# A change to a kernel

A Trainium2 kernel in raw Bass. Each change is traced through the code before it is run; then its result is given, and at the end why.

## The inputs

From the reference program:

~~~python
D_MODEL = 2048
BATCH = 1
SEQ = 256
DEPTH = 2
N_MIXERS = 2
POOL_WINDOWS = (2, 4, 8, 16)
N_POOL_GROUPS = 4
POOL_GROUP_DIM = D_MODEL // N_POOL_GROUPS
ATTN_PATTERNS = ((128, 1), (512, 4), (2048, 16))
N_ATTN_GROUPS = 3
HEAD_DIM = 128
N_SLOTS = 8
GROUP_WIDTH = N_SLOTS * HEAD_DIM
QKV_WIDTH = 3 * N_ATTN_GROUPS * GROUP_WIDTH
BLOCK = 128
N_TOTAL_HEADS = N_ATTN_GROUPS * N_SLOTS
D_FF = 4 * D_MODEL
LN_EPS = 1e-5
DEEPNORM_ALPHA = (2 * DEPTH) ** 0.25
DEEPNORM_BETA = (8 * DEPTH) ** -0.25
N_POOL_LAYERS = (DEPTH + 1) // 2
N_ATTN_LAYERS = DEPTH // 2
DEPTH_2 = 1
MIX_WIDTH = D_MODEL
SSM_WIDTH = MIX_WIDTH // 2
SSM_GROUP = 16
SSM_GROUPS = SSM_WIDTH // SSM_GROUP
SSM_STATE = 64
DT_MIN = 1e-3
DT_MAX = 1e-1
QK_NOPE_DIM = 128
QK_ROPE_DIM = 64
V_HEAD_DIM = 128
MLA_WIDTH = MIX_WIDTH - SSM_WIDTH
MLA_HEADS = MLA_WIDTH // V_HEAD_DIM
Q_LORA_RANK = D_MODEL // 4
KV_LORA_RANK = D_MODEL // 8
ROPE_THETA = 10000.0
Q_BLOCK = 128
CONV_WIDTH = 3
RMS_EPS = 1e-6
def setup_inputs(seed=0):
    out = dict(first_inputs(seed))
    for name, value in second_inputs(seed + 1).items():
        if name != "x":
            out[name + "_2"] = value
    return out
def setup_inputs(seed=0):
    import zlib
    import numpy as np
    out = dict(_drawn_inputs(seed))
    spreads = {}
    factors = {'attn_norm_w_2': 3.322,
     'ssm_lambda_re_2': 200.0,
     'ssm_lambda_im_2': 32.088,
     'ssm_log_dt_2': 35.856,
     'ssm_b_re_2': 44.576,
     'ssm_b_im_2': 45.088,
     'ssm_c_re_2': 44.448,
     'ssm_c_im_2': 44.68,
     'ssm_b_glu_2': 3.357}
    for name, (base, spread) in spreads.items():
        noise = np.random.default_rng([zlib.crc32(name.encode()), seed]).standard_normal(out[name].shape)
        drawn = base * np.exp(spread * noise) if base else spread * noise
        out[name] = __import__('jax').numpy.asarray(drawn.astype(out[name].dtype))
    for name, factor in factors.items():
        out[name] = (out[name] * factor).astype(out[name].dtype)
    return out
~~~

## The kernel

This version passes the check below. Parts that the changes do not touch are left out, as marked.

~~~python
from contextlib import ExitStack
import concourse.bass as bass
from concourse import mybir
F32 = mybir.dt.float32
F32R = mybir.dt.float32r
I32 = mybir.dt.int32
ALU = mybir.AluOpType
ACT = mybir.ActivationFunctionType
AX = mybir.AxisListType
P = 128
T = 256
D = 2048
# ... lines 13 to 69 left out
LO0, _l = {}, 0
for _name, _n in (("mix0", 4), ("mlp0", 4), ("mix1", 4), ("attn2", 4), ("q", 1), ("kv", 1), ("mla", 2), ("ffn2", 4)):
    LO0[_name] = _l
# ... lines 73 to 117 left out
def build(nc, x_t, x_rows, gain_rows, weights, ssm_compact, ssm_skip, features, consts, dist_table, ssm_lam, positions, out):
    with ExitStack() as ctx:
# ... lines 120 to 209 left out
        q_tmp = at("q_tmp", 12, [P, 4, T])
        kv_tmp = at("kv_tmp", 18, [P, 2, T])
        y_mix = at("y_mix", 24, [P, 8, T])
        m_prob_buf = at("m_prob_buf", 58, [P, 384])
        m_turned_buf = at("m_turned_buf", 59.5, [P, 384])
        k_rope = at("k_rope", 61, [ROPE, T])
        rope_a = at("rope_a", 62, [ROPE, T])
        mla_out = at("mla_out", 50, [P, 8, T])
        gelu_tmp = at("gelu_tmp", 65, [P, 8, T])
        gelu_hi = at("gelu_hi", 73, [P, 8, T], F32R)
        gelu_lo = at("gelu_lo", 81, [P, 8, T], F32R)
        gate_out = at("gate_out", 32, [P, 8, T])
        ssm_tmp = at("ssm_tmp", 40, [P, 8, T])
        ssm_hi = at("ssm_hi", 65, [P, 8, T], F32R)
        ssm_lo = at("ssm_lo", 32, [P, 8, T], F32R)
        mla_tmp = at("mla_tmp", 40, [P, 8, T])
        mla_hi = at("mla_hi", 0, [P, 8, T], F32R)
        mla_lo = at("mla_lo", 8, [P, 8, T], F32R)
        ps = ctx.enter_context(nc.psum_tensor("ps", [P, 8, 512], F32))
        drive_dram = nc.dram_tensor("drive_tables", (PAIRS, P, 2 * P), F32, kind="Internal").ap()
        read_dram = nc.dram_tensor("read_tables", (PAIRS, P, 3 * P), F32, kind="Internal").ap()
        def half(bank, h):
            return ps[:, bank, h * T:(h + 1) * T]
        def block_ps(b):
            return ps[:, 2 * b:2 * b + 2, :].rearrange("p b (h t) -> p (b h) t", t=T)
        def wait_used(eng, q, s=SLOTS - 1):
            eng.wait_ge(chunk_used, q * SLOTS + (SLOTS + s + 1))
        def up_quad(q0, g, per):
            return q0 if isinstance(g, int) and g == 0 else g * per + (q0 - 1)
        def m_buf(slot, a, b):
            return m_io[:, slot % 2, a:b, :].rearrange("p a t -> p (a t)")
        def fcol(name, i):
            return feat[:, bass.ds(FEAT[name] + i, 1)]
        def ccol(name, a=0, n=None, rows=P):
            n = dict(CONSTS)[name] - a if n is None else n
            return const[0:rows, CONST[name] + a:CONST[name] + a + n]
        landed = [sem(f"landed{i}") for i in range(SLOTS)]
        hi_ready, lo_ready, chunk_used = sem("hi_ready"), sem("lo_ready"), sem("chunk_used")
        x_landed = [sem(f"x_landed{i}") for i in range(4)]
        table_landed, lam_landed, out_landed = sem("table_landed"), sem("lam_landed"), sem("out_landed")
        ones_ready = sem("ones_ready")
        x_hi_ready, x_lo_ready, resid_landed, resid_ready = sem("x_hi_ready"), sem("x_lo_ready"), sem("resid_landed"), sem("resid_ready")
        tail_done, tok_var, tok_std, tok_xc, tok_turned, tok_y, x_scaled, row_used = (
            sem(n) for n in ("tail_done", "tok_var", "tok_std", "tok_xc", "tok_turned", "tok_y", "x_scaled", "row_used"))
        rows_landed = {n: sem("rows_landed_" + n) for n in ("mix0", "mlp0", "mix1", "mlp1", "final")}
        rows_biased, rows_squared, first_rstd = sem("rows_biased"), sem("rows_squared"), sem("first_rstd")
        block_free = sem("block_free")
        down_free = sem("down_free")
        tile_summed = sem("tile_summed")
        hidden_ready, hidden_hi, hidden_lo = sem("hidden_ready"), sem("hidden_hi"), sem("hidden_lo")
        conv_start, conv_done, sig_ready = sem("conv_start"), sem("conv_done"), sem("sig_ready")
        pad_ready, summed, pooled, pooled_hi, pooled_lo = (sem(n) for n in ("pad_ready", "summed", "pooled", "pooled_hi", "pooled_lo"))
        y_hi, y_lo, powers_ready = sem("y_hi"), sem("y_lo"), sem("powers_ready")
        norm_sq, norm_var, norm_std, norm_y, norm_hi, norm_lo = (
            sem(n) for n in ("norm_sq", "norm_var", "norm_std", "norm_y", "norm_hi", "norm_lo"))
        qk_summed, v_ready = sem("qk_summed"), sem("v_ready")
        scores_done, shift_ready, exp_done, prob_ready = sem("scores_done"), sem("shift_ready"), sem("exp_done"), sem("prob_ready")
        turned, turned_copied, head_done, head_hi, head_lo = (sem(n) for n in ("turned", "turned_copied", "head_done", "head_hi", "head_lo"))
        compact_landed, skip_landed, job_ready, job_turned, job_lags, job_copied, lags_copied, inner_ready, tables_stored, inner_stored = (
            sem(n) for n in ("compact_landed", "skip_landed", "job_ready", "job_turned", "job_lags", "job_copied", "lags_copied",
                             "inner_ready", "tables_stored", "inner_stored"))
        drive_landed = [sem(f"drive_landed{i}") for i in range(3)]
        read_landed, fill_free = sem("read_landed"), sem("fill_free")
        angles_ready, trig_ready, table_ready = sem("angles_ready"), sem("trig_ready"), sem("table_ready")
        drive_done, state_copied, scan_done, scan_rest_done, y_done, y_ready = (
            sem(n) for n in ("drive_done", "state_copied", "scan_done", "scan_rest_done", "y_done", "y_ready"))
        ssm_sq, ssm_var, ssm_root, ssm_high, ssm_low, y_other = (sem(n) for n in ("ssm_sq", "ssm_var", "ssm_root", "ssm_high", "ssm_low", "y_other"))
        gelu_sq, gelu_arg, gelu_sig, gelu_ready, gelu_hi_ready, gelu_lo_ready, glu_sig, gated = (
            sem(n) for n in ("gelu_sq", "gelu_arg", "gelu_sig", "gelu_ready", "gelu_hi_ready", "gelu_lo_ready", "glu_sig", "gated"))
        m_q, m_q_copied, m_kv_copied, rope_done, rope_ready, m_score, m_shift, m_exp, m_prob, m_turned, m_pt, m_out, m_out_copied = (
            sem(n) for n in ("m_q", "m_q_copied", "m_kv_copied", "rope_done", "rope_ready", "m_score", "m_shift", "m_exp", "m_prob",
                             "m_turned", "m_pt", "m_out", "m_out_copied"))
        act_steps, dve_steps, pool_steps = sem("act_steps"), sem("dve_steps"), sem("pool_steps")
        source = {"q": [(block_free, 2 + BLOCK["proj"] + 3)], "kv": [(block_free, 2 + BLOCK["proj"] + 4)],
                  "mla": [(m_out_copied, 4 * p + 4) for p in range(2)]}
        def norm_tmp(name):
            return {"q": q_tmp, "kv": kv_tmp, "mla": mla_tmp}[name][:]
        def norm_ps(name):
            return half({"q": 0, "kv": 1, "mla": 4}[name], 0)
        def down_ps(nb):
# ... lines 290 to 296 stand in the diff
            return a[:, tt, 512 * nb:512 * nb + 512]
        block = ctx.enter_context(nc.Block())
        def scan_view(pairs):
            return state[:, :, pairs, ROUND:].rearrange("p r s (j b) -> p r s j b", b=8)
        def scan_hop(eng, step, tmp, pairs, n, prev, cur, level, m):
            a, b = (tmp[:, i, 0:2 * n * m].rearrange("p (r s b) -> p r s b", r=2, s=n) for i in range(2))
            re = hop[:, level, 0:1, pairs].unsqueeze(3).to_broadcast([P, 2, n, m])
            cross = hop[:, level, 1:3, pairs].unsqueeze(3).to_broadcast([P, 2, n, m])
            step(eng.tensor_tensor(a, prev, re, ALU.mult))
            step(eng.tensor_tensor(b, prev[:, ::-1], cross, ALU.mult))
            step.settle()
            step(eng.tensor_tensor(a, a, b, ALU.add))
            step.settle()
            step(eng.tensor_tensor(cur, cur, a, ALU.add))
            step.settle()
        def scan_steps(eng, step, tmp, first, n, j0, j1):
            pairs = slice(first, first + n)
            sv = scan_view(pairs)
            for j in range(j0, j1):
                scan_hop(eng, step, tmp, pairs, n, sv[:, :, :, j - 1], sv[:, :, :, j], 0, 8)
        def scan_levels(eng, step, tmp, first, n):
            pairs = slice(first, first + n)
            ends = scan_view(pairs)[:, :, :, ROUND - 1]
            for level in range(3):
                d = 1 << level
                scan_hop(eng, step, tmp, pairs, n, ends[:, :, :, 0:8 - d], ends[:, :, :, d:8], 1 + level, 8 - d)
        def scan_carry(eng, step, tmp, first, n):
            m, pairs = ROUND - 1, slice(first, first + n)
            sv, shape = scan_view(pairs), [P, n, m, m]
            fa, fb = (tmp[:, i, 0:n * m * m].rearrange("p (s j b) -> p s j b", j=m, b=m) for i in range(2))
            for r, (pa, pb, o) in enumerate(((pow_re, pow_im, ALU.subtract), (pow_im, pow_re, ALU.add))):
                tgt = sv[:, r, :, 0:m, 1:8]
                step(eng.tensor_tensor(fa, pa[:, pairs, 0:m].unsqueeze(3).to_broadcast(shape),
                                       sv[:, 0, :, m, 0:m].unsqueeze(2).to_broadcast(shape), ALU.mult))
                step(eng.tensor_tensor(fb, pb[:, pairs, 0:m].unsqueeze(3).to_broadcast(shape),
                                       sv[:, 1, :, m, 0:m].unsqueeze(2).to_broadcast(shape), ALU.mult))
                step.settle()
                step(eng.tensor_tensor(tgt, tgt, fa, ALU.add))
                step.settle()
                step(eng.tensor_tensor(tgt, tgt, fb, o))
                step.settle()
        def scan_shift(eng, step, first, n):
            pairs = slice(first, first + n)
            step(eng.memset(state[:, :, pairs, 0:1], 0.0))
            step(eng.tensor_copy(state[:, :, pairs, 1:8], state[:, :, pairs, 8 * ROUND:8 * ROUND + 7]))
            step.settle()
        def times(eng, step, tmp, re, nim, re0, nim0, f_re, f_im, f_nim):
            for out_, fa, fb in ((re, f_re, f_im), (nim, f_nim, f_re)):
                step(eng.tensor_tensor(out_, re0, fa, ALU.mult))
                step(eng.tensor_tensor(tmp, nim0, fb, ALU.mult))
                step.settle()
                step(eng.tensor_tensor(out_, out_, tmp, ALU.add))
                step.settle()
        def copy_y(op, hf, n, rest):
            a, k = n // 4, n % 4
            banks, tiles = (slice(4, 6), slice(0, 4)) if hf == 0 else (slice(6, 7), slice(4, 6)) if rest else (slice(7, 8), slice(6, 8))
            src = ps[32 * k:32 * k + 32, banks, :].rearrange("p n (c a x) -> p (n c) a x", c=2, a=4)[:, :, a].rearrange(
                "p c (j b) -> p c j b", j=ROUND)
            dst = y_mix[32 * a:32 * a + 32, tiles, :].rearrange("p c (b j k) -> p c k j b", j=ROUND, k=STEP)[:, :, k]
            return op(dst, src, *rest)
        @block.sync
        def _(sp):
            def load(q, s, width=CW):
                sp.wait_ge(lo_ready, q * SLOTS + (s + 1))
                sp.dma_start(raw[:, s, 0:width],
                             weights[bass.ds(q * SLOTS + s, 1), :, 0:width].rearrange("a p c -> p (a c)")).then_inc(landed[s], 16)
            xv = x_t.rearrange("(n p) t -> p n t", p=P)
            for p in range(4):
                sp.dma_start(x_in[:, 4 * p:4 * p + 4, :], xv[:, 4 * p:4 * p + 4, :]).then_inc(x_landed[p], 16)
            def load_quads(q0, q1, widths=(CW,) * 4):
                with sp.Fori(q0, q1) as q:
                    for s in range(SLOTS):
                        load(q, s, widths[s])
            def load_attn(i0, i1):
                for i in range(i0, i1):
                    for s in range(SLOTS):
                        load(QUAD["attn"] + i, s, ATTN_WIDTHS[i % 3][s])
            def load_row(name):
                sp.dma_start(row[name][:], gain_rows[ROWS[name]].partition_broadcast(P)).then_inc(rows_landed[name[:-2]], 16)
            load_quads(0, QUAD["mlp0"] + 2)
# ... lines 377 to 406 left out
            sp.wait_ge(norm_lo, LO0["attn2"] + 4)
# ... lines 408 to 420 left out
            sp.wait_ge(norm_lo, LO0["ffn2"] + 4)
# ... lines 422 to 431 left out
        def _(act):
# ... lines 433 to 446 left out
            def norm_squares(name, src):
                act.wait_ge(norm_lo, LO0[name])
# ... lines 449 to 453 left out
            def norm_root(name):
                k = NORM[name]
                act.wait_ge(norm_lo, LO0[name])
# ... lines 457 to 469 left out
            def x_piece(name, y, p):
                n = 4 * TURNED[name] + p + 1
                gain, g0, bias, b0 = GAIN[name]
                if LO0[name] + p >= 2:
                    act.wait_ge(norm_lo, LO0[name] + max(0, p - 1))
# ... lines 475 to 874 left out
        def _(dve):
# ... lines 876 to 887 left out
            def norm(name, gain, src, dst_hi, dst_lo):
# ... lines 889 to 895 left out
                def lo(p):
                    dve.wait_ge(norm_hi, LO0[name] + p + 1)
                    a = slice(p * w, p * w + w)
                    dve.tensor_tensor(dst_lo[:, a, :], y[:, a, :], dst_hi[:, a, :].bitcast(F32), ALU.subtract).then_inc(norm_lo, 1)
# ... lines 900 to 945 left out
            def x_low(name, y, p):
                dve.wait_ge(norm_hi, LO0[name] + p + 1)
                a = slice(4 * p, 4 * p + 4)
                dve.tensor_tensor(xlo[:, a, :], y[:, p % 2], xhi[:, a, :].bitcast(F32), ALU.subtract).then_inc(norm_lo, 1)
# ... lines 950 to 1305 left out
            def rope(n, dst):
# ... lines 1307 to 1311 left out
                dve.tensor_tensor(dst, dst, rope_a[:], ALU.add).then_inc(rope_ready, 1)
            def rope_head(h):
                rope(h + 1, m_buf(h, 4, 5)[0:ROPE, :])
            def softmax_in(h):
                dve.wait_ge(m_score, h + 1)
                step(dve.tensor_tensor(m_prob_buf[:, 0:384], ps[:, 2, 0:384], ccol("causal"), ALU.add))
                step.settle()
                step(dve.tensor_reduce(m_max[:, 0:1], m_prob_buf[:, 0:128], AX.X, ALU.max))
                step(dve.tensor_reduce(m_max[:, 1:2], m_prob_buf[:, 128:384], AX.X, ALU.max))
                step.settle()
                dve.tensor_scalar(m_max[:], m_max[:], -MLA_SCALE, None, ALU.mult).then_inc(m_shift, 1)
            def softmax_out(h):
                dve.wait_ge(m_exp, h + 1)
                step(dve.reciprocal(m_den[:], m_den[:]))
                step.settle()
                dve.tensor_scalar(m_prob_buf[:, 0:128], m_prob_buf[:, 0:128], m_den[:, 0:1], None, ALU.mult)
                dve.tensor_scalar(m_prob_buf[:, 128:384], m_prob_buf[:, 128:384], m_den[:, 1:2], None, ALU.mult).then_inc(m_prob, 1)
            def gelu_in(hf):
                k = 2.0 * (2.0 / 3.141592653589793) ** 0.5
                t = gelu_tmp[:, 4 * hf:4 * hf + 4, :]
                dve.wait_ge(gelu_sq, hf + 1)
                step(dve.tensor_scalar(t, t, 0.044715 * k, k, ALU.mult, ALU.add))
                step.settle()
                dve.tensor_tensor(t, t, y_mix[:, 4 * hf:4 * hf + 4, :], ALU.mult).then_inc(gelu_arg, 1)
            def gelu_out(hf):
                u = y_mix[:, 4 * hf:4 * hf + 4, :]
                dve.wait_ge(gelu_sig, hf + 1)
                dve.tensor_tensor(u, u, gelu_tmp[:, 4 * hf:4 * hf + 4, :], ALU.mult).then_inc(gelu_ready, 1)
            def gelu_low(hf):
                u = y_mix[:, 4 * hf:4 * hf + 4, :]
                dve.wait_ge(gelu_hi_ready, hf + 1)
                dve.tensor_tensor(gelu_lo[:, 4 * hf:4 * hf + 4, :], u, gelu_hi[:, 4 * hf:4 * hf + 4, :].bitcast(F32),
                                  ALU.subtract).then_inc(gelu_lo_ready, 1)
            def gate_y(i):
                a = slice(2 * i, 2 * i + 2)
                dve.wait_ge(glu_sig, i + 1)
                dve.sem_inc(fill_free, 1)
                dve.tensor_tensor(y_mix[:, a, :], y_mix[:, a, :], gate_out[:, a, :], ALU.mult).then_inc(gated, 1)
            def gated_low(i):
                dve.wait_ge(ssm_high, i + 1)
                for k in range(2 * i, 2 * i + 2):
                    ins = dve.scalar_tensor_tensor(out=ssm_lo[:, k, :], in0=y_mix[:, k, :], scalar=fcol("ssm_out_norm_w_2", k),
                                                   in1=ssm_hi[:, k, :].bitcast(F32), op0=ALU.mult, op1=ALU.subtract)
                ins.then_inc(ssm_low, 1)
            def ssm_scale():
                dve.wait_ge(ssm_root, 1)
                step(dve.reciprocal(ssm_rstd[:], ssm_std[:]))
                step.settle()
            def add_ssm(nb):
                wait_used(dve, *PLACE["out_ssm", 2 * nb + 1])
                for tt in range(2):
                    r = row_block(resid, tt, nb)
                    ins = dve.scalar_tensor_tensor(out=r, in0=ps[:, fill_bank("out_ssm", nb) + tt, :], scalar=ssm_rstd[:, tt:tt + 1], in1=r,
                                                   op0=ALU.mult, op1=ALU.add)
                ins.then_inc(fill_free, 1)
            lo_mixer(4, 8)
            lo_mixer(8, 10)
            dve.wait_ge(powers_ready, 1)
            dve.wait_ge(state_copied, 3)
            steps_of(0, 1, 4)
            lo_mixer(10, 11)
            steps_of(0, 4, 7)
            lo_mixer(11, 12)
            steps_of(0, 7, 8)
            scan_levels(dve, step, scan_tmp, 0, SCAN_DVE)
            lo_mixer(12, 13)
            close_scan(0)
            lo_mixer(13, 14)
            dve.wait_ge(state_copied, 7)
            steps_of(1, 1, 3)
            lo_mixer(14, 15)
            steps_of(1, 3, 6)
            lo_mixer(15, 16)
            steps_of(1, 6, 8)
            lo_mixer(16, 17)
            scan_levels(dve, step, scan_tmp, 16, SCAN_DVE)
            close_scan(1)
            lo_mixer(17, 19)
            norm("q", "mla_q_norm_w_2", mix_in[:, 0:4, :], cq_hi, cq_lo)
            norm("kv", "mla_kv_norm_w_2", mix_in[:, 4:6, :], ckv_hi, ckv_lo)
            dve.wait_ge(trig_ready, 4)
            rope(0, k_rope[:])
            dve.wait_ge(y_done, 2)
            for n in range(16):
                ins = copy_y(dve.tensor_copy, 1, n, ())
            ins.then_inc(y_other, 1)
            rope_head(0)
            gelu_in(0)
            softmax_in(0)
            rope_head(1)
            softmax_out(0)
            gelu_in(1)
            for hf in range(2):
                gelu_out(hf)
            for hf in range(2):
                gelu_low(hf)
            lo_mixer(19, 20)
            for h in range(1, N_HEADS):
                softmax_in(h)
                if h < N_HEADS - 1:
                    rope_head(h + 1)
                softmax_out(h)
                if 2 <= h <= 5:
                    gate_y(h - 2)
                lo_mixer(2 * h + 18, 2 * h + 20)
                if 2 <= h <= 5:
                    gated_low(h - 2)
                if h == 6:
                    ssm_scale()
                    add_ssm(0)
            lo_mixer(34, 35)
            add_ssm(1)
            norm("mla", "mla_out_norm_w_2", mla_out, mla_hi, mla_lo)
            for nb in range(2, 4):
                lo_mixer(31 + 2 * nb, 33 + 2 * nb)
                add_ssm(nb)
            for nb in range(2):
                lo_mixer(39 + 2 * nb, 41 + 2 * nb)
                wait_used(dve, *PLACE["out_mla", 2 * nb + 1])
                n = FILL["out_mla", nb] + 1
                add_block(nb, fill_bank("out_mla", nb), fill_free, 1, n)
            last = [(nb, (b, b + 1), PLACE["out_mla", 2 * nb + 1], TAIL["out_mla"] + nb - 1)
                    for nb, b in ((2, fill_bank("out_mla", 2)), (3, fill_bank("out_mla", 3)))]
            tail("ffn2", last, fill_free, FILL["out_mla", 2], y_rms, QUAD["ffn"], lo_at=1, none=True)
            q0, h0, n = QUAD["ffn"], HIDDEN["ffn"], FF2 // HID
            def conv_rest(g, half_):
                dve.wait_ge(conv_start, g * 2 + (half_ + 1))
                for lag, tap in ((1, 1), (2, 0)):
                    for nt in range(4):
                        i = g * 4 + (half_ * (FF2 // P) + nt)
                        o = conv[:, 4 * half_ + nt, lag:T]
                        ins = dve.scalar_tensor_tensor(out=o, in0=up_sum[:, half_, nt, 0:T - lag],
                                                       scalar=fcol("ffn_conv_w_2", i + tap * (2 * FF2 // P)), in1=o,
                                                       op0=ALU.mult, op1=ALU.add)
                        if lag == 1:
                            step(ins)
                    if lag == 1:
                        step.settle()
                ins.then_inc(conv_done, 1)
                dve.wait_ge(conv_done, g * 2 + (half_ + 1))
            def group(g, q, q_up, adds, last=False):
                gate_sum, value_sum = up_sum[:, 0], up_sum[:, 1]
                conv_rest(g, 0)
                sum_tile(value_sum, q_up, 0, 0)
                lo1(q, 0)
                dve.wait_ge(sig_ready, g + 1)
                if not (isinstance(g, int) and g == 0):
                    dve.wait_ge(hidden_lo, g + h0)
                step(dve.tensor_tensor(hid[:], conv[:, 0:4, :], gate_sig[:], ALU.mult))
                for s in range(1, SLOTS):
                    sum_tile(value_sum, q_up, s, s)
                    lo1(q, s)
                conv_rest(g, 1)
                def value():
                    step.settle()
                    dve.tensor_tensor(hid[:], hid[:], conv[:, 4:8, :], ALU.mult).then_inc(hidden_ready, 1)
                def split(hi, lo):
                    dve.wait_ge(hidden_hi, g + (h0 + 1))
                    dve.tensor_tensor(lo[:], hid[:], hi[:].bitcast(F32), ALU.subtract).then_inc(hidden_lo, 1)
                if last:
                    value()
                for s in range(SLOTS):
                    if adds:
                        add_down(q, s)
                    else:
                        sum_tile(gate_sum, q, s, s)
                    lo1(q + 1, s)
                    if s == 0:
                        split(end_hi, end_lo) if last else value()
# ... lines 1481 to 1608 left out
        def _(pe):
# ... lines 1610 to 1648 left out
            def wide_first(name, q, free):
                pe.wait_ge(block_free, free)
                banks = FIRST_BANKS[name]
                for p in range(4):
                    ks = range(4 * p, 4 * p + 4)
                    pe.wait_ge(norm_hi, LO0[name] + p + 1)
# ... lines 1655 to 1661 left out
                    pe.wait_ge(norm_lo, LO0[name] + p + 1)
# ... lines 1663 to 1712 left out
            def block_first(name, q, free):
                pe.wait_ge(block_free, free)
                b = TURNED_IN[name][0]
                for p in range(4):
                    ks = range(4 * p, 4 * p + 4)
                    pe.wait_ge(norm_hi, LO0[name] + p + 1)
# ... lines 1719 to 1725 left out
                    pe.wait_ge(norm_lo, LO0[name] + p + 1)
# ... lines 1727 to 1827 left out
            def v_part(h, j):
                q = QUAD["attn"] + 3 * h
                if h == 0:
                    pe.wait_ge(norm_hi, LO0["mlp0"] + j + 1)
# ... lines 1832 to 1842 left out
                if h == 0:
                    pe.wait_ge(norm_lo, LO0["mlp0"] + j + 1)
# ... lines 1845 to 1963 left out
                    pe.wait_ge(block_free, n0 + i // 4 + 1)
                q, s = PLACE["proj", i]
                quad_tile(q, i // 4 % 2, i % 4, s, 1)
            block_first("attn2", QUAD["mixer"], n0 + 1)
            for i in range(4, 6):
                proj_tile(i)
            drive(0)
            drive(1)
            for i in range(6, 10):
                proj_tile(i)
            drive(2)
            drive(3)
            for i in range(10, 13):
                proj_tile(i)
            read_out(0)
            for i in range(13, 15):
                proj_tile(i)
            norm("q", mix_in)
            norm("kv", mix_in)
            rope(mix_in[:, 6, :], 3)
            read_out(1)
            def project_q(h):
                q, s = PLACE["mla", h]
                chunk(q, s)
                for j in range(2):
                    ins = tile(half(0, j), s, j * ROPE, 192, 4, cq_hi, cq_lo)
                ins.then_inc(m_q, 1)
            def project_kv(h):
                s = PLACE["mla", h][1]
                tile(half(1, 0), s, 768, 256, 2, ckv_hi, ckv_lo)
                for tt in range(2):
                    o = ps[:, 1, T + tt * HD:T + (tt + 1) * HD]
                    for k in range(2):
                        c, t = slice(768 + k * 256 + P, 768 + k * 256 + 256), slice(tt * P, tt * P + P)
                        pe.matmul(o, ckv_hi[:, k, t], whi[:, s, c], start=k == 0, stop=False)
                        pe.matmul(o, ckv_hi[:, k, t], wlo[:, s, c], start=False, stop=False)
                        ins = pe.matmul(o, ckv_lo[:, k, t], whi[:, s, c], start=False, stop=k == 1)
                ins.then_inc(chunk_used, 1)
            def rope_q(h):
                pe.wait_ge(m_q_copied, h + 1)
                rope(m_buf(h, 1, 2))
            def mla_scores(h):
                pe.wait_ge(m_kv_copied, h + 1)
                pe.wait_ge(rope_ready, h + 2)
                q, k, turned_q = m_buf(h, 0, 1), m_buf(h, 2, 3), m_buf(h, 4, 5)
                for qt in range(2):
                    o = ps[:, 2, 128 * qt:128 + 256 * qt]
                    t, keys = slice(qt * P, qt * P + P), slice(0, P + P * qt)
                    pe.matmul(o, q[:, t], k[:, keys], start=True, stop=False)
                    ins = pe.matmul(o, turned_q[0:ROPE, t], k_rope[:, keys], start=False, stop=True)
                ins.then_inc(m_score, 1)
            def mla_turn(h):
                pe.wait_ge(m_prob, h + 1)
                for b in range(3):
                    ins = pe.transpose(ps[:, 3, b * P:(b + 1) * P], m_prob_buf[:, b * P:(b + 1) * P], ccol("ident"))
                ins.then_inc(m_turned, 1)
            def mla_mix(h):
                pe.wait_ge(m_pt, h + 1)
                pt, v = m_turned_buf, m_buf(h, 3, 4)
                pe.matmul(ps[:, 4, 0:128], v[:, 0:HD], pt[:, 0:128], start=True, stop=True)
                pe.matmul(ps[:, 4, 128:256], v[:, 0:HD], pt[:, 128:256], start=True, stop=False)
                pe.matmul(ps[:, 4, 128:256], v[:, HD:2 * HD], pt[:, 256:384], start=False, stop=True).then_inc(m_out, 1)
            def fill_glu(i, j):
                n = FILL["glu", i]
                q, s = PLACE["glu", i]
                if j == 0:
                    if i == 0:
                        pe.wait_ge(y_ready, 2)
                        pe.wait_ge(y_other, 1)
                    if n >= 2:
                        pe.wait_ge(fill_free, n - 1)
                    chunk(q, s)
                ins = tile(half(6 + n % 2, j), s, j * P, 256, 8, gelu_hi, gelu_lo, (gelu_lo_ready, 0) if i + j == 0 else None)
                if j:
                    ins.then_inc(chunk_used, 1)
            def out_rows_tile(kind, i, tt):
                hi, lo = (ssm_hi, ssm_lo) if kind == "out_ssm" else (mla_hi, mla_lo)
                k0 = 4 * (i % 2)
                return rows_tile(ps[:, fill_bank(kind, i // 2) + tt, :], PLACE[kind, i][1], tt, range(k0, k0 + 4), hi, lo, i % 2 == 0, i % 2 == 1)
            def out_ready(kind, i):
# ... lines 2044 to 2050 stand in the diff
                    pe.wait_ge(norm_lo, LO0["mla"] + i + 1)
            def out_fill(kind, i, tt):
                if tt == 0:
                    out_ready(kind, i)
                ins = out_rows_tile(kind, i, tt)
                if tt:
                    ins.then_inc(chunk_used, 1)
            def fill(h, part):
                if 1 <= h <= 4:
                    fill_glu(h - 1, part)
                elif h >= 5:
                    out_fill("out_ssm", h - 5, part)
            def ssm_squares():
                pe.wait_ge(ssm_sq, 4)
                pe.wait_ge(rope_ready, N_HEADS + 1)
                for tt in range(2):
# ... lines 2067 to 2075 stand in the diff
            project_q(1)
            for h in range(N_HEADS):
                mla_scores(h)
                if h < N_HEADS - 1:
                    rope_q(h + 1)
                    project_kv(h + 1)
                if h < N_HEADS - 2:
                    project_q(h + 2)
                    mla_turn(h)
                    fill(h, 0)
                    mla_mix(h)
                    fill(h, 1)
                elif h == N_HEADS - 2:
                    fill(h, 0)
                    ssm_squares()
                    mla_turn(h)
                    fill(h, 1)
                    mla_mix(h)
                else:
                    fill(h, 0)
                    fill(h, 1)
                    mla_turn(h)
                    out_fill("out_ssm", 3, 0)
                    mla_mix(h)
            out_fill("out_ssm", 3, 1)
            out_fill("out_ssm", 4, 0)
            out_fill("out_ssm", 4, 1)
            norm("mla", mla_out)
            for i in range(5, 8):
                for tt in range(2):
                    out_fill("out_ssm", i, tt)
            for i in range(4):
                for tt in range(2):
                    out_fill("out_mla", i, tt)
            for tt in range(2):
                for i in range(4, 8):
                    if tt == 0:
                        out_ready("out_mla", i)
                    ins = out_rows_tile("out_mla", i, tt)
                    if tt:
                        ins.then_inc(chunk_used, 2 if i == 7 else 1)
                    elif i % 2:
                        ins.then_inc(tail_done, 1)
            turn_x("ffn2", xn, fill_free, FILL["out_mla", 2] + 4, 1)
            q0, b0, h0, n = QUAD["ffn"], BLOCK["ffn"], HIDDEN["ffn"], FF2 // HID
            w0 = WIDE["ffn"]
            def up(g, quad):
                for i in range(2):
                    wide_block(quad + i, g * 8 + (w0 + 4 * i - 3))
            wide_first("ffn2", q0, b0 + 1)
            wide_block(q0 + 1, w0 + 1)
            with pe.Fori(0, n - 1) as g:
                up(g + 1, g * 3 + (q0 + 2))
                down(g * 3 + (q0 + 4), g * 8 + UNITS["ffn"], g + (h0 + 1))
            down_last(q0 + 3 * n - 1, UNITS["ffn"] + 8 * (n - 1), h0 + n, end_hi, end_lo)
def shape_constants():
    import numpy as np
    t = np.zeros((P, N_CONST), np.float32)
    def put(name, a):
        t[:a.shape[0], CONST[name]:CONST[name] + a.shape[1]] = a
    put("ident", np.eye(P))
    far = 1e37
    dist = np.zeros((P, 3 * 384), np.float32)
    lag = np.arange(T)[:, None] - np.arange(T)[None, :]
    for g, (window, dil) in enumerate(((128, 1), (512, 4), (2048, 16))):
        ok = (lag >= 0) & (lag <= window) & (lag % dil == 0)
        d = np.where(ok, lag, far)
        dist[:, 384 * g:384 * g + 128] = d[:P, :P]
        dist[:, 384 * g + 128:384 * g + 384] = d[P:, :]
    c = np.where(lag >= 0, 0.0, -far)
    put("causal", np.concatenate([c[:P, :P], c[P:, :]], axis=1))
    n = N_GROUPS * N_HEADS
    put("slope", np.broadcast_to(-np.exp2(-8.0 * np.arange(1, n + 1) / n) / ATTN_SCALE, (P, n)))
    sel, rot, h = np.zeros((P, ROPE)), np.zeros((P, ROPE)), ROPE // 2
    for i in range(ROPE):
        sel[ROPE + i, i] = 1.0
    for i in range(h):
        rot[ROPE + h + i, i] = -1.0
        rot[ROPE + i, h + i] = 1.0
    put("sel", sel)
# ... lines 2156 to 2247 left out
~~~

## The check

Each version is built for the chip and then run in the instruction-level simulator with its race detector on. The run must end, and the outputs must be finite and agree with the reference within bounds. A version can fail by a data race, a semaphore race, a deadlock, NaN or inf, wrong values, a read of memory that it has not written, or a refusal by the build. The simulator fills memory that was never written with NaN and refuses most reads of bytes that still belong to an earlier tile.

## Change 1, to the kernel above

~~~diff
--- before.py
+++ after.py
@@ -290,7 +290,7 @@
             return ps[:, 4 + 2 * (nb % 2):6 + 2 * (nb % 2), :]
         def fill_bank(kind, nb):
             n = FILL[kind, nb]
-            return 2 if n >= 6 and n % 2 == 0 else 6
+            return 0 if n == 5 else 2 if n >= 6 and n % 2 == 0 else 6
         def rows_of(a, nb):
             return a[:, :, 512 * nb:512 * nb + 512]
         def row_block(a, tt, nb):
@@ -2044,7 +2044,7 @@
                 n = FILL[kind, i // 2]
                 chunk(*PLACE[kind, i])
                 if i % 2 == 0:
-                    pe.wait_ge(fill_free, n if n < 6 else n - 1)
+                    pe.wait_ge(fill_free, n if n < 5 else n - 1)
                 if i < 2 and kind == "out_ssm":
                     pe.wait_ge(ssm_low, 2 * i + 2)
                 elif i < 2:
@@ -2067,9 +2067,9 @@
                     for k in range(8):
                         ins = pe.matmul(ps[:, 5, tt:tt + 1], ssm_tmp[:, k, tt * P:tt * P + P], ones[:, 0:1], start=k == 0, stop=k == 7)
                 ins.then_inc(ssm_var, 1)
+            pe.wait_ge(norm_lo, LO0["q"] + 1)
+            project_q(0)
             pe.wait_ge(norm_lo, LO0["kv"] + 1)
-            pe.wait_ge(rope_ready, 1)
-            project_q(0)
             project_kv(0)
             pe.wait_ge(y_ready, 1)
             rope_q(0)
~~~

### Trace

1. The hunks.
- Hunk 1: `fill_bank` returns 0 when `n == 5`; that fill moves from PSUM banks 6,7 to banks 0,1. It touches `out_rows_tile` (PE) and `add_ssm` (DVE).
- Hunk 2: in `out_ready`, the wait on `fill_free` at n = 5 falls from 5 to 4.
- Hunk 3: PE waits `norm_lo >= LO0["q"] + 1`, runs `project_q(0)`, then waits `LO0["kv"] + 1` before `project_kv(0)`. The line `pe.wait_ge(rope_ready, 1)` is removed. It touches banks 0 and 1, `norm_lo`, `rope_ready`, `m_q`.

2. The value of n. `FILL` is left out. The printed counts fix it: `gate_y` raises `fill_free` four times (1 to 4), `add_ssm(0)` raises it to 5, `add_ssm(1)` to 6. `fill_glu` uses banks `6 + n % 2` and waits `n - 1`, which fits glu n = 0..3. The old out_ssm block 0 in banks 6,7 waits for n, all four gates, so n = 4. Then n = 5 is ("out_ssm", 1), fills i = 2 and 3.

3. Banks 0,1 for i = 2, 3. `fill(7, 0)` and `fill(7, 1)` are `out_fill("out_ssm", 2, tt)`: bank 0, then bank 1, with start set since `i % 2 == 0`. The last earlier writers are `project_q(7)` (issued at h = 5, bank 0) and `project_kv(7)` (issued at h = 6, bank 1). Are their copies out finished? At h = 6 `rope_q(7)` waits `m_q_copied >= 8`, and at h = 7 `mla_scores(7)` waits `m_kv_copied >= 8`. Both stand on PE before `fill(7, 0)`. These two waits close the question.

4. The open accumulation. Between i = 2 and the second half of i = 3 PE runs `mla_turn(7)` into bank 3 and `mla_mix(7)` into bank 4. The Trainium skill (PSUM — Partial Sum Buffer) states that a first matmul clears the written bits only in its own bank, so the sums in banks 0,1 survive. `norm("mla", ...)` uses bank 4. `add_ssm(1)` reads `fill_bank("out_ssm", 1) + tt`, banks 0,1 through the same function, after `wait_used` on i = 3.

5. Later use of banks 0,1. Fills n >= 6 stay in banks 2,3 or 6,7. n = 6 waits 5, n = 7 waits 6, so PE is ordered after `add_ssm(1)` from i = 6 on, ahead of `turn_x` and the ffn. n = 7 reuses 6,7, last read by `add_ssm(0)` (value 5), which the wait for 6 covers.

6. Hunk 2. n = 4 still waits 4; n = 5 waits 4, already met at i = 0. The old wait for 5 guarded banks 6,7, which n = 5 no longer writes. DVE reading 6,7 in `add_ssm(0)` beside PE writing 0,1 is a different bank. A lower wait adds no cycle.

7. Hunk 3, values. LO0: mix0 0, mlp0 4, mix1 8, attn2 12, q 16, kv 17. The waits are 17, then 18. DVE raises `norm_lo` in `lo(p)` of `norm("q")`, then of `norm("kv")`; 17 can only be the q increment, a value that ACT's `wait_ge(norm_lo, LO0[name])` for kv also uses. `project_q(0)` reads `cq_hi`, `cq_lo`; `lo` waits `norm_hi` first, so both are written at 17.

8. Bank 0 at `project_q(0)`. `norm_ps("q")` is `half(0, 0)`. Its readers lie on the chain to the normalised q and so before value 17; those lines are left out. `norm_ps("kv")` is bank 1, first rewritten by `project_kv(0)` after 18. Projection tiles 13, 14 have `i // 4 % 2 = 1`, banks 2,3; the source waits on `block_free` (+3, +4) precede the norms.

9. What did `rope_ready >= 1` order? It fires at the end of DVE's `rope(0, k_rope[:])`, after `trig_ready >= 4`, once DVE has read what PE's `rope(mix_in[:, 6, :], 3)` left in PSUM. The explicit 3 suggests bank 3 for that first call, away from the banks 0,1 that the norms hold. `rope_q` calls `rope` with its default; `ssm_squares` waits `rope_ready >= N_HEADS + 1` before writing bank 5, which points to bank 5 as that default. The `rope` bodies are left out.

10. PE writes between the removed wait and the next `rope_ready` wait: banks 0, 1, the `rope_q(0)` bank, bank 0 again. Bank 3 is first written by `mla_turn(0)`, behind `mla_scores(0)` with `rope_ready >= 2`, which also covers `k_rope`. `project_q(1)` follows `m_q_copied >= 1`. `rope_q(0)` follows `y_ready >= 1`, which frees banks 4,5.

11. Indirect orders. `m_q` and `chunk_used` now fire without `rope(0)` behind them. ACT's copies then write `m_io`, whose placement is left out; DVE's `rope(0)` names `k_rope` and `rope_a` at 61 and 62. If `rope_done` is one counter, PE's increments are in matmul order and DVE waits for rising values. No printed line shows an overlap.

12. Forecast. Hunks 1 and 2 close on printed waits. The riskiest new access is the write to banks 0,1 in `fill(7, ...)`, closed by `m_q_copied >= 8` and `m_kv_copied >= 8`. The residual doubt is the removed `rope_ready` wait, where the printed lines show `rope_ready >= 2` guarding bank 3 and `k_rope`. A pass is expected, with a data race the likeliest alternative.

Verdict before the run: it passes the check (chance of passing: 72 in 100).

### Result

The version failed with a data race.

~~~text
RaceCondition: Single-core race (core 0)
WRITE(rope_a_111) without proper synchronization with prior op READ(rope_a_111) which is DVE instruction #1218, but this WRITE is only synchronized with DVE instructions through #1217.
Prior Instruction I-4088 : DVE TensorTensor wait:S[dve_steps]>=314 out=[dt.float32@k_rope_110_set:[[256, 64], [1, 256]]] in=[dt.float32@k_rope_110_set:[[256, 64], [1, 256]], dt.float32@rope_a_111_set:[[256, 64], [1, 256]]] op=AluOpType.add  update:S[rope_ready]++1
Current Instruction I-4107 : DVE TensorTensor wait:S[rope_done]>=2 out=[dt.float32@rope_a_111_set:[[256, 64], [1, 256]]] in=[dt.float32@ps_set+2560:[[4096, 64], [1, 256]], dt.float32@rope_cos_set:[[256, 64], [1, 256]]] op=AluOpType.mult  update:S[dve_steps]++1
~~~

## Trying a fix

The message names two DVE instructions. I-4088, #1218, reads `rope_a` and raises `rope_ready`: the closing add of `rope(0, k_rope[:])`. I-4107 overwrites `rope_a` after `rope_done>=2`: the first multiply of `rope_head(0)`, ordered only through #1217. `rope` uses one scratch for every call, and the add raises `rope_ready`, which DVE does not wait on in any printed line. The order ran through PE: `rope_ready >= 1`, then `rope_q(0)`, whose rotation supplies, very likely, the second `rope_done`. Hunk 3 removed `pe.wait_ge(rope_ready, 1)`, so the second `rope_done` no longer implies the first add's end. A repair must order that add before `rope_q(0)`. A DVE wait would also serve; this place restores the chain and leaves both projections early. Later heads keep it: `mla_scores(h)` waits `h + 2` before `rope_q(h + 1)`.

~~~diff
--- before.py
+++ after.py
@@ -2072,4 +2072,5 @@
             pe.wait_ge(norm_lo, LO0["kv"] + 1)
             project_kv(0)
+            pe.wait_ge(rope_ready, 1)
             pe.wait_ge(y_ready, 1)
             rope_q(0)
~~~

With PE holding `rope_q(0)` until `rope_ready >= 1`, the second `rope_done` again follows the add that reads `rope_a`. No count changes. DVE can reach 1 because PE issues its first `rope` before the wait, so no cycle appears. The remaining risk is an access by the early projections or ACT's copies of them into left-out placements, or a race in the moved fill that this one hid; the printed waits cover banks 0 and 1. Chance of passing: 86 in 100.

The patched version passed the check.

The pass confirms that PE's wait before `rope_q(0)` restores the missing order; the patched version was not run on a chip. It removes the reported race and leaves both early projections in place. It gives up the overlap of `rope_q(0)` with DVE's `rope(0)`; the DVE wait that the try names would leave that overlap possible. So the try's "A repair must order that add before `rope_q(0)`" is too strict: the add need only be ordered before the write of `rope_a` in `rope_head(0)`. That `rope_q(0)` supplies the second `rope_done` rests on left-out lines. Hunks 1 and 2 were not tested alone.

## Why change 1 failed

The rule that decides the case fits the checker's message: a DVE write needs a semaphore chain, or an explicit drain, between it and an earlier DVE read of the same bytes, although both are on the same engine. Before the change that chain ran from DVE to PE and back, through a wait whose visible purpose was to order PE. The DVE wait in between, `y_done >= 2`, likely follows from `read_out(1)`, which PE issues earlier, so it carries no such order.

On a chip (not run) harm is not shown. The Trainium skill (VectorE: DVE Perf Modes) measures a hazard for read-after-write between consecutive DVE ops, removed by one intervening op; this pair is write-after-read with 16 `copy_y` ops between.

The trace in hindsight. Step 11 named the buffer and let it go: "DVE's `rope(0)` names `k_rope` and `rope_a` at 61 and 62", then "No printed line shows an overlap." It looked for a different buffer placed over `rope_a`, and never asked who touches `rope_a` next under its own name.

The write itself lies in left-out lines, but the printed code showed the read and the reuse: `rope_head(h)` calls the same `rope`, with no `step.settle()` after its last line and no printed DVE wait on `rope_ready` before `rope_head(0)`. Steps 9 and 10 listed only the PE writes, the PSUM banks and PE's read of `k_rope` that the removed wait guarded. Step 11's remark on `rope_done` missed that a later increment could carry the completion of `rope(0)` back to DVE.

Step 12 called the fill in banks 0,1 the riskiest access, while the fault lay in hunk 3. It did name the removed `rope_ready` wait as the residual doubt, but weighed only bank 3 and `k_rope` against it and so wrongly expected a pass.

To carry over. When a wait on another engine's semaphore is removed, follow every increment that used to come after it to the engines that wait for it, the one that raised the semaphore included, and check whether a later access there to bytes used before that semaphore was raised depended on the chain.
